# Differential attention: the per-block normalisation tail becomes a staged generator driven from the unit loop, with a deeper small-tile pool

A Trainium2 kernel in Tile, reviewed for correctness before it was run.

## The reference

~~~python
import math
import jax, jax.numpy as jnp
from jax import lax
import numpy as np
D_MODEL = 2048
BATCH = 1
SEQ = 512
DEPTH = 2
HEAD_DIM = 128
RET_HEADS = 6
RET_W = RET_HEADS * HEAD_DIM
RET_CHUNK = 128
DIFF_HEADS = 4
DIFF_QK = HEAD_DIM // 2
DIFF_W = DIFF_HEADS * HEAD_DIM
Q_BLOCK = 128
LRU_W = 768
LRU_BLOCKS = 8
LRU_BW = LRU_W // LRU_BLOCKS
CONV_W = 4
LRU_C = 8.0
D_MIX = RET_W + DIFF_W + LRU_W
SPLIT_SIZES = (RET_W, RET_W, RET_W, RET_W,
               DIFF_W, DIFF_W, DIFF_W, DIFF_W,
               LRU_W, LRU_W)
D_IN = sum(SPLIT_SIZES)
ROPE_THETA = 10000.0
EPS = 1e-6
kernel_name = "hybrid_retention_diffattn_rglru_block"
def rms_norm(x, g=None):
    x32 = x.astype(jnp.float32)
    y = x32 * lax.rsqrt(jnp.mean(x32 * x32, axis=-1, keepdims=True) + EPS)
    if g is not None:
        y = y * g.astype(jnp.float32)
    return y.astype(x.dtype)
def rope(x, positions, inv_freq):
    ang = positions.astype(jnp.float32)[..., None] * inv_freq
    cos = jnp.cos(ang)[:, :, None, :].astype(x.dtype)
    sin = jnp.sin(ang)[:, :, None, :].astype(x.dtype)
    x1, x2 = jnp.split(x, 2, axis=-1)
    return jnp.concatenate([x1 * cos - x2 * sin, x2 * cos + x1 * sin], axis=-1)
def retention(q, k, v, positions):
    B, S, H, D = q.shape
    dt = q.dtype
    inv = 1.0 / (ROPE_THETA ** jnp.linspace(0.0, 1.0, D // 2, dtype=jnp.float32))
    q = rope(q, positions, inv)
    k = rope(k, positions, inv) * (D ** -0.5)
    log_g = jnp.log1p(-jnp.power(2.0, -5.0 - jnp.arange(H, dtype=jnp.float32)))
    C = RET_CHUNK
    N = S // C
    idx = jnp.arange(C, dtype=jnp.float32)
    rel = idx[:, None] - idx[None, :]
    intra_decay = jnp.where(rel[None] >= 0,
                            jnp.exp(jnp.maximum(rel, 0.0)[None] * log_g[:, None, None]),
                            0.0).astype(dt)
    qc = q.reshape(B, N, C, H, D)
    kc = k.reshape(B, N, C, H, D)
    vc = v.reshape(B, N, C, H, D)
    scores = jnp.einsum('bnihd,bnjhd->bnhij', qc, kc) * intra_decay
    o_intra = jnp.einsum('bnhij,bnjhe->bnihe', scores, vc)
    k_w = jnp.exp((C - 1.0 - idx)[:, None] * log_g[None, :]).astype(dt)
    kv = jnp.einsum('bnjhd,bnjhe->nbhde', kc * k_w[:, :, None], vc)
    chunk_decay = jnp.exp(C * log_g)[None, :, None, None].astype(kv.dtype)
    def step(state, kv_n):
        return state * chunk_decay + kv_n, state
    _, s_prev = lax.scan(step, jnp.zeros_like(kv[0]), kv)
    q_w = jnp.exp((idx + 1.0)[:, None] * log_g[None, :]).astype(dt)
    o_cross = jnp.einsum('bnihd,nbhde->bnihe', qc * q_w[:, :, None], s_prev)
    return (o_intra + o_cross).reshape(B, S, H, D)
def diff_attention(q, k, v, positions, lam):
    B, S, H, _, DQ = q.shape
    inv = 1.0 / (ROPE_THETA ** (jnp.arange(0, DQ, 2, dtype=jnp.float32) / DQ))
    q = rope(q.reshape(B, S, H * 2, DQ), positions, inv).reshape(B, S, H, 2, DQ) * (DQ ** -0.5)
    k = rope(k.reshape(B, S, H * 2, DQ), positions, inv).reshape(B, S, H, 2, DQ)
    kpos = jnp.arange(S)
    def block(i):
        qb = lax.dynamic_slice_in_dim(q, i * Q_BLOCK, Q_BLOCK, axis=1)
        s = jnp.einsum('bqhcd,bkhcd->bhcqk', qb, k).astype(jnp.float32)
        qpos = i * Q_BLOCK + jnp.arange(Q_BLOCK)
        s = jnp.where(kpos[None, :] <= qpos[:, None], s, -jnp.inf)
        p = jax.nn.softmax(s, axis=-1)
        w = p[:, :, 0] - lam * p[:, :, 1]
        return jnp.einsum('bhqk,bkhe->bqhe', w.astype(v.dtype), v)
    o = lax.map(block, jnp.arange(S // Q_BLOCK))
    return jnp.transpose(o, (1, 0, 2, 3, 4)).reshape(B, S, H, v.shape[-1])
def rg_lru(x, conv_w, conv_b, wa, ba, wx, bx, lam):
    B, S, W = x.shape
    xp = jnp.pad(x, ((0, 0), (CONV_W - 1, 0), (0, 0)))
    xc = conv_b + xp[:, 0:S] * conv_w[0]
    for j in range(1, CONV_W):
        xc = xc + xp[:, j:j + S] * conv_w[j]
    xb = xc.reshape(B, S, LRU_BLOCKS, LRU_BW)
    r = jax.nn.sigmoid(jnp.einsum('bsnk,nkj->bsnj', xb, wa).reshape(B, S, W) + ba)
    i = jax.nn.sigmoid(jnp.einsum('bsnk,nkj->bsnj', xb, wx).reshape(B, S, W) + bx)
    log_a = (LRU_C * r.astype(jnp.float32)) * jax.nn.log_sigmoid(lam.astype(jnp.float32))
    a = jnp.exp(log_a)
    mult = jnp.sqrt(-jnp.expm1(2.0 * log_a))
    b = mult * (i * xc).astype(jnp.float32)
    def combine(left, right):
        a1, b1 = left
        a2, b2 = right
        return a1 * a2, a2 * b1 + b2
    _, h = lax.associative_scan(combine, (a, b), axis=1)
    return h.astype(x.dtype)
def setup_inputs(seed: int = 0) -> dict:
    key = jax.random.key(seed)
    ks = jax.random.split(key, 20)
    f32 = jnp.float32
    x = jax.random.normal(ks[0], (BATCH, SEQ, D_MODEL), f32)
    positions = jnp.broadcast_to(jnp.arange(SEQ, dtype=jnp.int32), (BATCH, SEQ))
    pre_norm_g = 1.0 + 0.05 * jax.random.normal(ks[1], (DEPTH, D_MODEL), f32)
    w_in = jax.random.normal(ks[2], (DEPTH, D_MODEL, D_IN), f32) * (D_MODEL ** -0.5)
    diff_lambda_q1 = 0.1 * jax.random.normal(ks[3], (DEPTH, DIFF_QK), f32)
    diff_lambda_k1 = 0.1 * jax.random.normal(ks[4], (DEPTH, DIFF_QK), f32)
    diff_lambda_q2 = 0.1 * jax.random.normal(ks[5], (DEPTH, DIFF_QK), f32)
    diff_lambda_k2 = 0.1 * jax.random.normal(ks[6], (DEPTH, DIFF_QK), f32)
    diff_subln_g = 1.0 + 0.05 * jax.random.normal(ks[7], (DEPTH, HEAD_DIM), f32)
    lru_conv_w = jax.random.normal(ks[8], (DEPTH, CONV_W, LRU_W), f32) * (CONV_W ** -0.5)
    lru_conv_b = 0.01 * jax.random.normal(ks[9], (DEPTH, LRU_W), f32)
    lru_wa = jax.random.normal(ks[10], (DEPTH, LRU_BLOCKS, LRU_BW, LRU_BW), f32) * (LRU_BW ** -0.5)
    lru_ba = 0.01 * jax.random.normal(ks[11], (DEPTH, LRU_W), f32)
    lru_wx = jax.random.normal(ks[12], (DEPTH, LRU_BLOCKS, LRU_BW, LRU_BW), f32) * (LRU_BW ** -0.5)
    lru_bx = 0.01 * jax.random.normal(ks[13], (DEPTH, LRU_W), f32)
    u = jax.random.uniform(ks[14], (DEPTH, LRU_W), f32, minval=0.9, maxval=0.999)
    s = u ** (1.0 / LRU_C)
    lru_lambda = jnp.log(s) - jnp.log1p(-s)
    w_out = jax.random.normal(ks[15], (DEPTH, D_MIX, D_MODEL), f32) * (D_MIX ** -0.5)
    post_norm_g = 1.0 + 0.05 * jax.random.normal(ks[16], (DEPTH, D_MODEL), f32)
    return {"x": x, "positions": positions, "pre_norm_g": pre_norm_g, "w_in": w_in,
            "diff_lambda_q1": diff_lambda_q1, "diff_lambda_k1": diff_lambda_k1,
            "diff_lambda_q2": diff_lambda_q2, "diff_lambda_k2": diff_lambda_k2,
            "diff_subln_g": diff_subln_g, "lru_conv_w": lru_conv_w, "lru_conv_b": lru_conv_b,
            "lru_wa": lru_wa, "lru_ba": lru_ba, "lru_wx": lru_wx, "lru_bx": lru_bx,
            "lru_lambda": lru_lambda, "w_out": w_out, "post_norm_g": post_norm_g}
def reference(x, positions, pre_norm_g, w_in, diff_lambda_q1, diff_lambda_k1,
              diff_lambda_q2, diff_lambda_k2, diff_subln_g, lru_conv_w, lru_conv_b,
              lru_wa, lru_ba, lru_wx, lru_bx, lru_lambda, w_out, post_norm_g):
    B, S, _ = x.shape
    split_idx = [int(v) for v in np.cumsum(SPLIT_SIZES)[:-1]]
    for l in range(DEPTH):
        h = rms_norm(x, pre_norm_g[l])
        proj = jnp.einsum('bsd,de->bse', h, w_in[l])
        (rq, rk, rv, rg, dq, dk, dv, dg, lx, lg) = jnp.split(proj, split_idx, axis=-1)
        ro = retention(rq.reshape(B, S, RET_HEADS, HEAD_DIM),
                       rk.reshape(B, S, RET_HEADS, HEAD_DIM),
                       rv.reshape(B, S, RET_HEADS, HEAD_DIM), positions)
        ret_out = rms_norm(ro).reshape(B, S, RET_W) * jax.nn.silu(rg)
        lam_init = 0.8 - 0.6 * math.exp(-0.3 * l)
        lam = (jnp.exp(jnp.sum(diff_lambda_q1[l] * diff_lambda_k1[l]).astype(jnp.float32))
               - jnp.exp(jnp.sum(diff_lambda_q2[l] * diff_lambda_k2[l]).astype(jnp.float32))
               + lam_init)
        do = diff_attention(dq.reshape(B, S, DIFF_HEADS, 2, DIFF_QK),
                            dk.reshape(B, S, DIFF_HEADS, 2, DIFF_QK),
                            dv.reshape(B, S, DIFF_HEADS, HEAD_DIM), positions, lam)
        diff_out = (rms_norm(do, diff_subln_g[l]) * (1.0 - lam_init)).reshape(B, S, DIFF_W) * jax.nn.silu(dg)
        lru_out = rg_lru(lx, lru_conv_w[l], lru_conv_b[l], lru_wa[l], lru_ba[l],
                         lru_wx[l], lru_bx[l], lru_lambda[l]) * jax.nn.silu(lg)
        mixed = jnp.concatenate([ret_out, diff_out, lru_out], axis=-1)
        y = jnp.einsum('bse,ed->bsd', mixed, w_out[l])
        x = x + rms_norm(y, post_norm_g[l])
    return x
_drawn_inputs = setup_inputs
def setup_inputs(seed=0):
    import zlib
    import numpy as np
    out = dict(_drawn_inputs(seed))
    spreads = {}
    factors = {'lru_ba': 49.682, 'lru_bx': 29.224}
    for name, (base, spread) in spreads.items():
        noise = np.random.default_rng([zlib.crc32(name.encode()), seed]).standard_normal(out[name].shape)
        drawn = base * np.exp(spread * noise) if base else spread * noise
        out[name] = __import__('jax').numpy.asarray(drawn.astype(out[name].dtype))
    for name, factor in factors.items():
        out[name] = (out[name] * factor).astype(out[name].dtype)
    return out
~~~

## The kernel before

This version passed the check below.

Parts that the change does not touch are left out, as marked.

~~~python
import math
from collections import deque
from itertools import chain
from contextlib import ExitStack
from fractions import Fraction
import numpy as np
import concourse.bass as bass
import concourse.tile as tile
from concourse import mybir
from concourse._compat import with_exitstack
F32 = mybir.dt.float32
F32R = mybir.dt.float32r
I32 = mybir.dt.int32
BF16 = mybir.dt.bfloat16
AF = mybir.ActivationFunctionType
ALU = mybir.AluOpType
AX = mybir.AxisListType
PSUM = bass.MemoryType.PSUM
DRAM = bass.MemoryType.DRAM
P = 128
DM = 2048
S = 512
DEPTH = 2
NK = DM // P
NT = S // P
D_MIX = 2048
RET_H = 6
DIFF_H = 4
LRU_W = 768
LRU_T = LRU_W // P
BW = 96
EPS = 1e-6
NU = 77
WBUFS = 3
NEXT, ADD, LOAD = 1, 2, 4
NWARM = 9
NPOOL = 4
LEAD, SLEAD, RLEAD, NLEAD = 4, 8, 6, 2
DEFER = 3
HP = 300
XLEAD = {0: 0, 1: 1, 2: 2, 4: 3, 5: 4, 6: 5}
C_RQ, C_RV, C_RG, C_DQ, C_DK, C_DV, C_DG, C_LX = 0, 1536, 2304, 3072, 3584, 4096, 4608, 5120
K_LRU, K_RET, K_DIFF = 0, 6, 12
PP_G, PP_CW, PP_CB, PP_BA, PP_BX, PP_LAM, PP_SUB, PP_SB, PP_N = 0, 16, 40, 46, 52, 58, 64, 65, 69
CP_INV, CP_SGN, CP_KW, CP_KD, CP_G1, CP_G2, CP_N = 0, 1, 2, 8, 14, 20, 26
CM_ID, CM_RET, CM_DIFF, CM_N = 0, 128, 256, 768
_INV_RET = [
    1065353216, 1063071321, 1061099790, 1059396409, 1057924709, 1056341746, 1054144565, 1052246229,
    1050606087, 1049189025, 1047353397, 1045237791, 1043409929, 1041830679, 1040466226, 1038387316,
    1036350251, 1034590252, 1033069632, 1031712886, 1029442674, 1027481237, 1025786578, 1024322413,
    1022704600, 1020518671, 1018630055, 1016998312, 1015588504, 1013719326, 1011614550, 1009796049,
    1008224885, 1006867417, 1004756202, 1002729568, 1000978578, 999465745, 998072996, 995814407,
    993863012, 992177030, 990720361, 989067887, 986893149, 985014201, 983390812, 981988222,
    980085658, 977991660, 976182470, 974619350, 973268833, 971125476, 969109218, 967367195,
    965862107, 964433539, 962186513, 960245111, 958567761, 957118550, 955431585, 953267991,
]
_INV_DIFF = [
    1065353216, 1061157137, 1058010522, 1054337179, 1050798235, 1047712803, 1043732615, 1040747895,
    1036831949, 1033475085, 1030116802, 1026341397, 1023510243, 1019364175, 1016180025, 1012562930,
    1008981770, 1005959600, 1001931932, 998911607, 995049016, 991652109, 988353832, 984533390,
    981668463, 977573004, 974350870, 970790693, 967166816, 964208661, 960132947, 957076594,
]
def _pieces(scale, bits, count):
    rest = Fraction(62831853071795864769252867665590057683943387987502, 10 ** 49) * scale
    unit = Fraction(2) ** int(rest).bit_length()
    out = []
    for _ in range(count):
        unit /= 2 ** bits
        q = rest // unit * unit
        rest -= q
        out.append(float(q))
    return out
class Pass:
    def __init__(self, form, wsrc, kts, banks, act, evac, defer=False):
        self.form, self.wsrc, self.kts = form, wsrc, kts
        self.banks, self.act, self.evac, self.defer = banks, act, evac, defer
class Pair:
    def __init__(self, w1, w2, act, sums, out1, out2):
        self.w, self.act, self.sums, self.out = (w1, w2), act, sums, (out1, out2)
        self.x, self.kept = {}, {}
A11_B11, A12_B21, S1_T1, S2_T2, S4_B22, S3_T3, A22_T4 = range(7)
SUM_OF = {S1_T1: 0, S2_T2: 1, S3_T3: 2, S4_B22: 3}
UNITS = [(A11_B11, c) for c in range(4)] + [
    (s, c) for both in ((S1_T1, S3_T3), (S2_T2, S4_B22), (A12_B21, A22_T4)) for c in range(4) for s in both]
@with_exitstack
def tile_hybrid_trunk(ctx, tc, x, xt, pos, ppar, lamqk, w_in, gw, w_out, postg, cp, cm, out):
    nc = tc.nc
    V, A, G, T = nc.vector, nc.scalar, nc.gpsimd, nc.tensor
    ctx.enter_context(tc.manual_schedule(engines={mybir.EngineType.SP}))
    const = ctx.enter_context(tc.tile_pool(name="const", bufs=1))
    up = ctx.enter_context(tc.tile_pool(name="up", bufs=NU))
    wp = ctx.enter_context(tc.tile_pool(name="wp", bufs=WBUFS))
    tp = ctx.enter_context(tc.tile_pool(name="tp", bufs=8))
    pb = ctx.enter_context(tc.tile_pool(name="pb", bufs=4, space=PSUM))
    pm = ctx.enter_context(tc.tile_pool(name="pm", bufs=3, space=PSUM))
    pa = ctx.enter_context(tc.tile_pool(name="pa", bufs=1, space=PSUM))
    dp = ctx.enter_context(tc.tile_pool(name="dp", bufs=1, space=DRAM))
    uid = [0]
    def nm(s):
        uid[0] += 1
        return f"{s}_{uid[0]}"
    def U(s, dt=F32):
        return up.tile([P, S], dt, tag="u", name=nm(s))
    def tiny(s, n):
        t = tp.tile([P, 32], F32, tag="tiny", name=nm(s))
        return t[:, :n]
    def SM(s):
        return pm.tile([P, S], F32, tag="sm", name=nm(s))
    x2 = x.rearrange("b s d -> (b s) d")
    out2 = out.rearrange("b s d -> (b s) d")
    xs = dp.tile([S, DM], F32, name="xs")
    cmt = const.tile([P, CM_N], F32, name="cmt")
    cpt = const.tile([P, CP_N], F32, name="cpt")
    ident = cmt[:, CM_ID:CM_ID + P]
    mret = cmt[:, CM_RET:CM_RET + P]
    pp = []
    for l in range(DEPTH):
        pp.append(const.tile([P, PP_N], F32, name=f"pp{l}"))
    nc.scalar.dma_start(pp[0], ppar[0])
    mhalf = const.tile([P, 8], F32, name="mhalf")
    G.memset(mhalf, -0.5)
    ones = const.tile([P, 1], F32, name="ones")
    G.memset(ones, 1.0)
    A.activation(ones, ones, AF.Identity)
    ones2 = const.tile([P, 1], F32, name="ones2")
    passes = []
    chunk_list = []
    chunk_tiles = {}
    steps = {}
    loaded = [0, 0, 0, 0]
    last_copy = [None]
    def load_raw(src):
        raw = wp.tile([P, 2, S], F32, tag="raw", name=nm("raw"))
        nc.sync.dma_start(raw, src.rearrange("p (k c) -> p k c", k=2))
        return raw
    def split_tiles():
        return (wp.tile([P, 2, S], F32R, tag="whi", name=nm("whi")),
                wp.tile([P, 2, S], F32R, tag="wlo", name=nm("wlo")))
    def split(hi, lo, raw):
        last_copy[0] = A.copy(hi, raw)
        V.tensor_tensor(lo, raw, hi, op=ALU.subtract)
    def load_chunk(i):
        p, c = chunk_list[i]
        yield
        yield
        if len(p.banks) < NT:
            raw = load_raw(p.wsrc[c])
        yield
        if i:
            if len(p.banks) == NT:
                raw = load_raw(p.wsrc[c])
            hi, lo = split_tiles()
            split(hi, lo, raw)
        else:
            src = p.wsrc[0].rearrange("p (k c) -> p k c", k=2)
            raw = wp.tile([P, 2, S], F32, tag="raw", name=nm("raw"))
            hi, lo = split_tiles()
            for a in range(2):
                load_xt(a)
                nc.sync.dma_start(raw[:, a:a + 1, :], src[:, a:a + 1, :])
                split(hi[:, a:a + 1, :], lo[:, a:a + 1, :], raw[:, a:a + 1, :])
        chunk_tiles[i] = (hi, lo)
        yield
    def load_unit(i):
        p, (s, c) = chunk_list[i]
        w1, w2 = p.w
        if s == A11_B11:
            src = p.x[c] = [U("wx"), U("wx")]
# ... lines 169 to 196 left out
    def ensure(i):
        for step, more in ((0, 0), (1, 0), (2, 0), (3, 0), (0, NEXT), (1, NEXT), (2, NEXT), (0, ADD), (1, ADD), (0, LOAD)):
            while loaded[step] <= min(i + more, len(chunk_list) - 1):
                n = loaded[step]
                if n not in steps:
                    steps[n] = (load_unit if isinstance(chunk_list[n][0], Pair) else load_chunk)(n)
                with tc.high_priority(HP):
                    next(steps[n])
                loaded[step] += 1
    side = deque()
    def pump(n=1):
        for _ in range(n):
            for g in list(side)[:1]:
                try:
                    next(g)
                except StopIteration:
                    side.remove(g)
    def drain():
        while side:
            pump()
    def until(done):
        while not done():
            assert side
            pump()
    cbase = [0]
    def run_pass(p):
        nb = len(p.banks)
        ps = {b: pb.tile([P, S], F32, tag="big", name=nm("big")) for b in p.banks}
# ... lines 225 to 261 left out
    def run_pair(p, begin, loads):
# ... lines 263 to 304 left out
        for n, (s, c) in enumerate(UNITS):
            if (s, c) in begin:
                task = begin[s, c]()
                if task is not None:
                    side.append(task)
            if s in SUM_OF:
                until(lambda: (SUM_OF[s], c) in p.sums.parts)
            ensure(base + n + 2)
            hi, lo = chunk_tiles.pop(base + n)
            for t in range(2):
                if c == 0:
                    ps[s, t] = pb.tile([P, S], F32, tag="big", name=nm("big"))
                for kk in range(2):
                    ah, al = (stationary(s, c, kk, part)[:, t * P:(t + 1) * P] for part in range(2))
                    for m, (wt, at) in enumerate(((hi, ah), (hi, al), (lo, ah))):
                        T.matmul(ps[s, t], lhsT=at, rhs=wt[:, kk, :], start=(c == kk == m == 0),
                                 stop=(c == 3 and kk == 1 and m == 2))
                if c == 3:
                    held[s][t] = U("held")
                    with tc.high_priority(HP):
                        A.copy(held[s][t], ps.pop((s, t)))
            if n in (11, 19, 27):
                side.append({11: join_first, 19: join_right, 27: join_left}[n]())
            if n > 11:
                next(loads)
            pump()
    class Sums:
# ... lines 332 to 339 left out
        def make(self, c):
# ... lines 341 to 346 left out
            yield
            last = None
            for n in (0, 2, 1, 3):
                t = plain[n, c] = U("sf")
                for kk in range(2):
                    cols = slice(kk * 256, (kk + 1) * 256)
                    m1, m2 = f[2 * c + kk], f[2 * c + kk + 8]
                    a11, a21, a12, a22 = m1[:, :256], m1[:, 256:], m2[:, :256], m2[:, 256:]
                    a, b = ((a21, a22), (a11, plain[0, c][:, cols]), (a11, a21), (a12, plain[1, c][:, cols]) if n == 3 else None)[n]
                    V.tensor_tensor(t[:, cols], a, b, op=ALU.subtract)
                if last is not None:
                    self.split(last, c)
                last = n
# ... lines 360 to 372 left out
    cos_r = const.tile([P, S], F32, name="cos_r")
    sin_r = const.tile([P, S], F32, name="sin_r")
    cos_d = const.tile([P, S], F32, name="cos_d")
    sin_d = const.tile([P, S], F32, name="sin_d")
    magic = 12582912.0
    def tables():
# ... lines 379 to 383 left out
        V.tensor_copy(r, pi_)
        V.tensor_scalar(r, r, cpt[:, CP_INV:CP_INV + 1], None, op0=ALU.mult)
        yield
        tau = 2.0 * math.pi
        def turns(src, unit):
            k = U("turn")
            V.tensor_scalar(k, src, 1.0 / unit, magic, op0=ALU.mult, op1=ALU.add)
            V.tensor_scalar(k, k, -magic, None, op0=ALU.add)
            return k
        def take(k, piece):
# ... lines 394 to 437 left out
    ssx = const.tile([P, NT, 4], F32, name="ssx")
    ssy = const.tile([P, NT, 4], F32, name="ssy")
    msy = const.tile([P, NT], F32, name="msy")
    rstd = const.tile([P, NT], F32, name="rstd")
    junk = const.tile([P, S], F32, name="junk")
    lamneg = const.tile([P, DEPTH], F32, name="lamneg")
    lruc = const.tile([P, DEPTH, LRU_T], F32, name="lruc")
    subg = const.tile([P, DEPTH], F32, name="subg")
    def rsqrt_mean(dst, src, n, w):
        t = tiny("ms", w)
        V.tensor_scalar(t, src, 1.0 / n, EPS, op0=ALU.mult, op1=ALU.add)
        G.tensor_tensor(dst, t, mhalf[:, :w], op=ALU.pow)
    def layer_params(l):
        lam_init = 0.8 - 0.6 * math.exp(-0.3 * l)
        lq = U("lq")
        nc.sync.dma_start(lq[:, :256], lamqk[l].partition_broadcast(P))
        d = tiny("dots", 2)
        for j in range(2):
            V.tensor_tensor(lq[:, 256 + 64 * j:320 + 64 * j], lq[:, 128 * j:128 * j + 64],
                            lq[:, 128 * j + 64:128 * j + 128], op=ALU.mult)
            V.tensor_reduce(d[:, j:j + 1], lq[:, 256 + 64 * j:320 + 64 * j], op=ALU.add, axis=AX.X)
        yield
        two = tiny("two", 8)
        V.memset(two, 2.0)
        log2e = 1.4426950408889634
        V.tensor_scalar(d, d, log2e, None, op0=ALU.mult)
        e = tiny("e", 2)
        G.tensor_tensor(e, two[:, :2], d, op=ALU.pow)
        yield
        V.tensor_tensor(lamneg[:, l:l + 1], e[:, 1:2], e[:, 0:1], op=ALU.subtract)
        V.tensor_scalar(lamneg[:, l:l + 1], lamneg[:, l:l + 1], -lam_init, None, op0=ALU.add)
        V.tensor_scalar(subg[:, l:l + 1], pp[l][:, PP_SUB:PP_SUB + 1], 1.0 - lam_init, None, op0=ALU.mult)
        lam = pp[l][:, PP_LAM:PP_LAM + LRU_T]
        na = tiny("na", LRU_T)
        V.tensor_scalar(na, lam, -1.0, None, op0=ALU.mult)
        V.tensor_tensor(na, na, lam, op=ALU.min)
        V.tensor_scalar(na, na, log2e, None, op0=ALU.mult)
        u = tiny("u", LRU_T)
        G.tensor_tensor(u, two[:, :LRU_T], na, op=ALU.pow)
        yield
        den = tiny("den", LRU_T)
        V.tensor_scalar(den, u, 2.0, None, op0=ALU.add)
        V.reciprocal(den, den)
        V.tensor_tensor(u, u, den, op=ALU.mult)
        s2 = tiny("s2", LRU_T)
        V.tensor_tensor(s2, u, u, op=ALU.mult)
        acc = tiny("acc", LRU_T)
        V.tensor_scalar(acc, s2, 1.0 / 19, 1.0 / 17, op0=ALU.mult, op1=ALU.add)
        for n in (15, 13, 11, 9, 7, 5, 3, 1):
            V.tensor_tensor(acc, acc, s2, op=ALU.mult)
            V.tensor_scalar(acc, acc, 1.0 / n, None, op0=ALU.add)
        V.tensor_tensor(acc, acc, u, op=ALU.mult)
        mn = tiny("mn", LRU_T)
        V.tensor_scalar(mn, lam, 0.0, None, op0=ALU.min)
        V.scalar_tensor_tensor(acc, acc, -2.0, mn, op0=ALU.mult, op1=ALU.add)
        V.tensor_scalar(lruc[:, l, :], acc, 8.0, None, op0=ALU.mult)
        yield
    def layer_rstd(st):
        ss = tiny("ss", NT)
        V.tensor_reduce(ss, ssx, op=ALU.add, axis=AX.X)
        rsqrt_mean(rstd, ss, DM, NT)
        yield
        ps = SM("rsb")
        for tb in range(NT):
            rb = tp.tile([P, P], F32, tag="rb", name=nm("rb"), bufs=2)
            V.tensor_copy(rb, rstd[:, tb:tb + 1].to_broadcast([P, P]))
            T.transpose(ps[:, tb * P:(tb + 1) * P], rb, ident)
        st["rsb"] = U("rsb")
        V.tensor_copy(st["rsb"], ps)
        yield
    prepared = [False]
    def lead(n):
        for _ in range(n):
            yield
    def ready():
        prepared[0] = True
        yield
    def wait_ready():
        while not prepared[0]:
            yield
    def scale_tables(st):
        yield from wait_ready()
        for name, table in (("cos_d", cos_d), ("sin_d", sin_d), ("cos_r", cos_r), ("sin_r", sin_r)):
            st[name] = U(name)
            V.tensor_tensor(st[name], table, st["rsb"], op=ALU.mult)
            if name[0] == "s":
                yield
        st["turned"] = 0
    def rope(st, raw, dst, key, kind):
        while st["turned"] is None:
            yield
        t2 = U("rt2")
        if kind == "ret":
            cos, sin = st["cos_r"], st["sin_r"]
            swaps, w = ((0, 64), (64, 0)), 64
        else:
            cos, sin = st["cos_d"], st["sin_d"]
            swaps, w = ((0, 32), (32, 0), (64, 96), (96, 64)), 32
        for a, b in swaps:
            V.tensor_tensor(t2[b:b + w, :], raw[a:a + w, :], sin[a:a + w, :], op=ALU.mult)
            if w == 32 and a == 32:
                yield
        V.tensor_tensor(raw, raw, cos, op=ALU.mult)
        V.tensor_tensor(raw, raw, t2, op=ALU.add)
        st["turned"] += 1
        if st["turned"] == 8:
            del st["cos_d"], st["sin_d"]
        elif st["turned"] == 20:
            del st["cos_r"], st["sin_r"]
        if kind == "ret":
            dst[key] = raw
        yield
        if kind != "ret":
            yield from stack(st, raw, key, kind)
    def stack(st, nat, h, kind):
        lo_, hi_ = slice(0, 64), slice(64, 128)
        s0, s1 = U("st", F32R), U("st", F32R)
        if kind == "dq":
            A.copy(s0[lo_, :], nat[lo_, :])
            A.copy(s1[hi_, :], nat[hi_, :])
            V.tensor_tensor(s0[hi_, :], nat[lo_, :], s0[lo_, :], op=ALU.subtract)
            V.tensor_tensor(s1[lo_, :], nat[hi_, :], s1[hi_, :], op=ALU.subtract)
            st["dqs"][h] = (s0, s1)
        else:
            A.copy(s0[lo_, :], nat[lo_, :])
            A.copy(s1[hi_, :], nat[hi_, :])
            A.copy(s0[hi_, :], nat[lo_, :])
            A.copy(s1[lo_, :], nat[hi_, :])
            k0, k1 = U("kl", F32R), U("kl", F32R)
            G.memset(k0[hi_, :].bitcast(F32), 0.0)
            G.memset(k1[lo_, :].bitcast(F32), 0.0)
            V.tensor_tensor(k0[lo_, :], nat[lo_, :], s0[lo_, :], op=ALU.subtract)
            V.tensor_tensor(k1[hi_, :], nat[hi_, :], s1[hi_, :], op=ALU.subtract)
            st["dks"][h] = (s0, s1, k0, k1)
        yield
    def evac_rope(st, ps, dst, key, kind):
        raw = U("qk")
        A.copy(raw, ps)
        side.append(rope(st, raw, dst, key, kind))
    def diff_attention(l, st):
        dv = st["dv"]
        st["dod"] = {}
        units = [(i, h) for i in range(NT) for h in range(DIFF_H)]
        s0s, s1s, wts, accs, pws = {}, {}, {}, {}, {}
        def stage_a(i, h):
            n = (i + 1) * P
            if h == 0:
                s0s[i] = tiny("s0", 4)
                s1s[i] = tiny("s1", 4)
            mx = tiny("mx", 2)
            prob = []
            sc = []
            for c in range(2):
                ps = SM("sc")
                sc.append(ps)
                blk = slice(i * P, (i + 1) * P)
                qs, ks, kl = st["dqs"][h][c], st["dks"][h][c], st["dks"][h][2 + c]
                T.matmul(ps[:, :n], lhsT=qs[:, blk], rhs=ks[:, :n], start=True, stop=False)
                T.matmul(ps[:, :n], lhsT=qs[:, blk], rhs=kl[:, :n], start=False, stop=True)
            for c in range(2):
                V.tensor_tensor_reduce(out=sc[c][:, :n], in0=sc[c][:, :n],
                                       in1=cmt[:, CM_DIFF + S - n:CM_DIFF + S], scale=1.0, scalar=-3e38,
                                       op0=ALU.add, op1=ALU.max, accum_out=mx[:, c:c + 1])
            V.tensor_scalar(mx, mx, -0.125, None, op0=ALU.mult)
            for c, sums in ((0, s0s[i]), (1, s1s[i])):
                p = U("pr")
                A.activation(p[:, :n], sc[c][:, :n], AF.Exp, bias=mx[:, c:c + 1], scale=0.125,
                             accum_out=sums[:, h:h + 1])
                prob.append(p)
            cc = tiny("cc", 1)
            V.reciprocal(cc, s1s[i][:, h:h + 1])
            V.scalar_tensor_tensor(cc, cc, lamneg[:, l:l + 1], s0s[i][:, h:h + 1], op0=ALU.mult, op1=ALU.mult)
            V.scalar_tensor_tensor(prob[0][:, :n], prob[1][:, :n], cc, prob[0][:, :n], op0=ALU.mult, op1=ALU.add)
            pws[i, h] = prob[0]
        def stage_b(i, h):
            n = (i + 1) * P
            w = pws.pop((i, h))
            ps = SM("wT")
            for kb in range(i + 1):
                T.transpose(ps[:, kb * P:(kb + 1) * P], w[:, kb * P:(kb + 1) * P], ident)
            wt = U("wT")
            A.copy(wt[:, :n], ps[:, :n])
            wts[i, h] = wt
        def stage_c(i, h):
            if h == 0:
                accs[i] = pa.tile([P, S], F32, tag="acc", name=nm("acc"))
            wt = wts.pop((i, h))
            for kb in range(i + 1):
                T.matmul(accs[i][:, h * P:(h + 1) * P], lhsT=wt[:, kb * P:(kb + 1) * P],
                         rhs=dv[kb][:, h * P:(h + 1) * P], start=(kb == 0), stop=(kb == i))
            if h == DIFF_H - 1:
                o = U("dod")
                V.tensor_copy(o, accs[i])
                sq = U("dsq")
                A.activation(sq, accs[i], AF.Square)
                ss = tiny("dss", 4)
                V.tensor_reduce(ss, sq.rearrange("p (h e) -> p h e", h=DIFF_H), op=ALU.add, axis=AX.X)
                r0 = tiny("r0", 4)
                V.reciprocal(r0, s0s[i])
                V.tensor_tensor(ss, ss, r0, op=ALU.mult)
                V.tensor_tensor(ss, ss, r0, op=ALU.mult)
                f = tiny("df", 4)
                rsqrt_mean(f, ss, P, 4)
                V.tensor_tensor(f, f, r0, op=ALU.mult)
                o3 = o.rearrange("p (h e) -> p h e", h=DIFF_H)
                V.tensor_tensor(o3, o3, f[:, :, None].to_broadcast([P, DIFF_H, P]), op=ALU.mult)
                st["dod"][i] = o
        A.activation(ones2, ones, AF.Exp)
        yield
        for n in range(len(units) + 2):
            if n < len(units):
                stage_a(*units[n])
            if 0 <= n - 1 < len(units):
                stage_b(*units[n - 1])
            if 0 <= n - 2 < len(units):
                stage_c(*units[n - 2])
            yield
            if n < 4 or units[min(n, 15)][0] >= 2:
                yield
    def evac_dv(st):
        def f(tb, ps):
            t = U("dv")
            A.activation(t, ps, AF.Identity, scale=rstd[:, tb:tb + 1])
            st["dv"][tb] = t
        return f
    def silu_gate(ps, tb, width, name):
        s = U(name)
        A.activation(s[:, :width], ps, AF.Sigmoid, scale=rstd[:, tb:tb + 1])
        return s
    def evac_dg(st):
        def f(tb, ps):
            s = silu_gate(ps, tb, S, "dgs")
            V.scalar_tensor_tensor(s, ps, rstd[:, tb:tb + 1], s, op0=ALU.mult, op1=ALU.mult)
            st["dg"][tb] = s
        return f
    def diff_final(l, st):
        for tb in range(NT):
            V.tensor_tensor(st["dod"][tb], st["dod"][tb], st["dg"][tb], op=ALU.mult)
        yield
        for h in range(DIFF_H):
            ps = SM("dT")
            for tb in range(NT):
                T.transpose(ps[:, tb * P:(tb + 1) * P], st["dod"][tb][:, h * P:(h + 1) * P], ident)
            hi, lo = U("mhi", F32R), U("mlo", F32R)
            A.activation(hi, ps, AF.Identity, scale=subg[:, l:l + 1])
            V.scalar_tensor_tensor(lo, ps, subg[:, l:l + 1], hi, op0=ALU.mult, op1=ALU.subtract)
            st["mix"][K_DIFF + h] = (hi, lo)
            yield
    def lru_half(l, st, hf):
        pr = pp[l]
        wts = []
        for g in range(2):
            raw, hi, lo = U("gwr"), U("gwh", F32R), U("gwl", F32R)
            nw = 4 * BW
            nc.sync.dma_start(raw[:BW, :nw], gw[l, hf, g])
            A.copy(hi[:BW, :nw], raw[:BW, :nw])
            V.tensor_tensor(lo[:BW, :nw], raw[:BW, :nw], hi[:BW, :nw], op=ALU.subtract)
            wts.append((hi, lo))
        yield
        xc, xh, xl = [], [], []
        x4h, x4l = U("x4h", F32R), U("x4l", F32R)
        for j in range(3):
            t = 3 * hf + j
            lx = st["lx"][t]
            cw = [pr[:, PP_CW + 4 * t + q:PP_CW + 4 * t + q + 1] for q in range(4)]
            c = U("xc")
            V.tensor_scalar(c, lx, cw[3], pr[:, PP_CB + t:PP_CB + t + 1], op0=ALU.mult, op1=ALU.add)
            for q in (2, 1, 0):
                d = 3 - q
                V.scalar_tensor_tensor(c[:, d:], lx[:, :S - d], cw[q], c[:, d:], op0=ALU.mult, op1=ALU.add)
            h = U("xh", F32R)
            A.copy(h, c)
            A.copy(x4h[32 * j:32 * j + 32, :], c[BW:P, :])
            lo = U("xl", F32R)
            V.tensor_tensor(lo[:BW, :], c[:BW, :], h[:BW, :], op=ALU.subtract)
            V.tensor_tensor(x4l[32 * j:32 * j + 32, :], c[BW:P, :], h[BW:P, :], op=ALU.subtract)
            xc.append(c), xh.append(h), xl.append(lo)
            yield
        xh.append(x4h), xl.append(x4l)
        gates = [[U("gt") for _ in range(3)] for _ in range(2)]
        for g in range(2):
            wh, wl = wts[g]
            for b in range(4):
                ps = SM("gate")
                cols = slice(b * BW, (b + 1) * BW)
                for n, (wt, at) in enumerate(((wh, xh[b]), (wh, xl[b]), (wl, xh[b]))):
                    T.matmul(ps[:BW, :], lhsT=wt[:BW, cols], rhs=at[:BW, :], start=(n == 0), stop=(n == 2))
                if b < 3:
                    bcol = (PP_BA, PP_BX)[g] + 3 * hf + b
                    A.activation(gates[g][b][:BW, :], ps[:BW, :], AF.Sigmoid, bias=pr[:BW, bcol:bcol + 1])
                else:
                    bcol = PP_SB + 2 * g + hf
                    for j in range(3):
                        A.activation(gates[g][j][BW:P, :], ps[32 * j:32 * j + 32, :], AF.Sigmoid,
                                     bias=pr[32 * j:32 * j + 32, bcol:bcol + 1])
# ... lines 733 to 736 left out
        for j in range(3):
# ... lines 738 to 745 left out
            V.scalar_tensor_tensor(a2, a2, 1.0, th, op0=ALU.add, op1=ALU.mult)
            nms.append(a2), as_.append(a)
            yield
        for j in range(3):
# ... lines 750 to 781 left out
    def ret_head(l, st, h):
# ... lines 783 to 791 left out
        V.scalar_tensor_tensor(sT.rearrange("p (n i) -> p n i", n=NT), ps.rearrange("p (n i) -> p n i", n=NT),
                               cpt[:, CP_KW + h:CP_KW + h + 1], mret[:, None, :].to_broadcast([P, NT, P]),
                               op0=ALU.mult, op1=ALU.mult)
        kn = U("kn")
# ... lines 796 to 809 left out
        for n in range(NT):
            T.matmul(po[:, n * P:(n + 1) * P], lhsT=sT[:, n * P:(n + 1) * P], rhs=v[:, n * P:(n + 1) * P],
                     start=True, stop=(n == 0))
            if n:
                T.matmul(po[:, n * P:(n + 1) * P], lhsT=q[:, n * P:(n + 1) * P],
                         rhs=sst[:, (n - 1) * P:n * P], start=False, stop=True)
        sq = U("rsq")
        A.activation(sq, po, AF.Square)
        ss = tiny("rss", 4)
        V.tensor_reduce(ss, sq.rearrange("p (n e) -> p n e", n=NT), op=ALU.add, axis=AX.X)
        V.tensor_scalar(ss, ss, cpt[:, CP_G2 + h:CP_G2 + h + 1], EPS, op0=ALU.mult, op1=ALU.add)
        f = tiny("rf", 4)
        G.tensor_tensor(f, ss, mhalf[:, :4], op=ALU.pow)
        V.tensor_scalar(f, f, cpt[:, CP_G1 + h:CP_G1 + h + 1], None, op0=ALU.mult)
        o = U("ro")
        V.tensor_tensor(o.rearrange("p (n e) -> p n e", n=NT), po.rearrange("p (n e) -> p n e", n=NT),
                        f[:, :, None].to_broadcast([P, NT, P]), op=ALU.mult)
        st["ro"][h] = o
        del st["rq"][h], st["rk"][h], st["rv"][h]
# ... lines 829 to 846 left out
    def evac_rvg(st, items):
        def f(tb, ps):
# ... lines 849 to 852 left out
            for j, (kind, h) in enumerate(items):
# ... lines 854 to 858 left out
                if kind == "v":
                    if j % 2:
                        A.activation(dst, src, AF.Identity, scale=rstd[:, tb:tb + 1])
                    else:
                        V.tensor_scalar(dst, src, rstd[:, tb:tb + 1], None, op0=ALU.mult)
                else:
                    V.scalar_tensor_tensor(dst, src, rstd[:, tb:tb + 1], s[:, j * P - g0:(j + 1) * P - g0],
# ... lines 866 to 884 left out
    def out_y(l, st, n):
        def f(tb, src):
            A.activation(junk, src, AF.Square, accum_out=ssy[:, tb, n:n + 1])
            y = st["y"][tb, n] = U("y") if n in (0, 3) else src
            if n == 3:
                ms = tiny("sy", 1)
                V.scalar_tensor_tensor(ms, ssy[:, tb, 3:4], 1.0 / DM, msy[:, tb:tb + 1], op0=ALU.mult, op1=ALU.add)
                st["ry"][tb] = tiny("ry", 1)
                G.tensor_tensor(st["ry"][tb], ms, mhalf[:, :1], op=ALU.pow)
            V.tensor_tensor(y, src, st["pg"][n], op=ALU.mult)
            if n < 3 and all((tb, m) in st["y"] for m in range(3)):
                ss = tiny("sy", 1)
                V.tensor_reduce(ss, ssy[:, tb, :3], op=ALU.add, axis=AX.X)
                V.tensor_scalar(msy[:, tb:tb + 1], ss, 1.0 / DM, EPS, op0=ALU.mult, op1=ALU.add)
            if n == 3 and l == DEPTH - 1:
                for q in range(4):
                    finish(l, st, tb, q)
            elif n == 3:
                if tb % 2:
                    for q in range(4):
                        for t in (tb - 1, tb):
                            finish(l, st, t, q)
                    side.append(squares(st, (tb - 1, tb)))
        return f
    def finish(l, st, tb, n):
# ... lines 910 to 912 left out
        dst = out2 if last else xs
        eng = nc.sync if last and tb >= 2 else nc.gpsimd
        eng.dma_start(dst[tb * P:(tb + 1) * P, n * S:(n + 1) * S], y)
        if not last:
            hn = st["next"]["h"]
            ps = SM("hT")
            for j in range(4):
# ... lines 920 to 928 left out
    def new_state():
        return {k: {} for k in ("h", "dq", "dk", "dqs", "dks", "dv", "dg", "lx", "lg", "lh", "rq", "rk", "rv", "rg", "ro",
                                "mix", "mf", "y", "ry", "xr", "pg")} | {"turned": None}
    states = [new_state() for _ in range(DEPTH)]
    for l in range(DEPTH - 1):
        states[l]["next"] = states[l + 1]
    allk = list(range(NK))
    layer_passes = []
    for l in range(DEPTH):
        st = states[l]
        W = w_in[l]
# ... lines 940 to 976 left out
        WO = w_out[l]
        st["sums"] = Sums(st["mf"], st["mix"])
        seq.append((Pass("B", WO[0], allk, tbs, st["mix"], out_y(l, st, 0)), []))
        seq.append((Pair(WO[1], WO[2], st["mix"], st["sums"], out_y(l, st, 1), out_y(l, st, 2)), []))
        for g in ([0, 1], [2, 3]):
            seq.append((Pass("B", WO[3], allk, g, st["mix"], out_y(l, st, 3)), []))
        layer_passes.append(seq)
        for p, _ in seq:
            passes.append(p)
            for u in UNITS if isinstance(p, Pair) else range(len(p.kts) // 2):
                chunk_list.append((p, u))
    st = states[0]
    xts = {}
# ... lines 990 to 998 left out
    def start_norm():
        nc.sync.dma_start(cmt, cm)
        acc = {}
        for k in range(NK):
            j = int(k % NPOOL == 1)
            sq = U("xsq")
            with tc.high_priority(HP):
                A.activation(sq, xts[k], AF.Square)
                if j in acc:
                    (V, G)[j].tensor_tensor(acc[j], acc[j], sq, op=ALU.add)
                else:
                    acc[j] = sq
            if k % 2:
                yield
# ... lines 1013 to 1021 left out
    warm = const.tile([P, S], BF16, name="warm")
# ... lines 1023 to 1027 left out
    for k in range(NK):
        if k % 2 == 0 and k // 2 in XLEAD:
            ensure(XLEAD[k // 2])
        if k > 1:
            load_xt(k)
        start_h(k)
    for l in range(DEPTH):
        st = states[l]
        if l == 0:
            side.append(chain(start_norm(), lead(LEAD), tables(), layer_params(0), layer_params(1), ready(), scale_tables(st)))
        else:
            side.append(chain(lead(RLEAD), layer_rstd(st), scale_tables(st)))
        for i, (p, tasks) in enumerate(layer_passes[l]):
            if i == 13:
                drain()
                side.append(st["sums"].all())
            if i in (13, 15):
                load_gain(l, st, 0 if i == 13 else 3)
# ... lines 1046 to 1050 left out
            for t in tasks:
                side.append(t())
def _constants():
    f32 = np.float32
# ... lines 1055 to 1061 left out
    sc = P ** -0.5
    cp[:, CP_KW:CP_KW + 6] = np.exp(-(idx[:, None] + 1.0) * lg[None, :]) * sc
    cp[:, CP_KD:CP_KD + 6] = np.exp((P - 1.0 - idx[:, None]) * lg[None, :]) * sc
    cp[:, CP_G1:CP_G1 + 6] = np.exp((idx[:, None] + 1.0) * lg[None, :])
    cp[:, CP_G2:CP_G2 + 6] = np.exp(2.0 * (idx[:, None] + 1.0) * lg[None, :]) / P
    cm = np.zeros((P, CM_N), f32)
    cm[:, CM_ID:CM_ID + P] = np.eye(P)
    i = np.arange(P)
    cm[:, CM_RET:CM_RET + P] = (i[None, :] >= i[:, None])
    cm[:, CM_DIFF + 384:CM_DIFF + 512] = np.where(i[None, :] <= i[:, None], 0.0, -1e30)
    return cp, cm
def _lru_order():
# ... lines 1074 to 1093 left out
def _gate_blocks(inp):
    w = np.stack([np.asarray(inp["lru_wa"]), np.asarray(inp["lru_wx"])], axis=1)
    w = w.reshape(DEPTH, 2, 2, 4, BW, BW)
    return w.transpose(0, 2, 1, 4, 3, 5).reshape(DEPTH, 2, 2, BW, 4 * BW)
# ... lines 1098 to 1101 left out
def kernel(**inputs):
# ... lines 1103 to 1109 left out
    rows = np.concatenate([D_MIX - LRU_W + lru, np.arange(D_MIX - LRU_W)])
    lam = np.concatenate([np.asarray(inputs[f"diff_lambda_{n}"]) for n in ("q1", "k1", "q2", "k2")], axis=1)
    arrays = {
        "in_x": x,
# ... lines 1114 to 1126 left out
    args = [nc.dram_tensor(k, v.shape, mybir.dt.from_np(v.dtype), kind="ExternalInput").ap()
            for k, v in arrays.items()]
    args.append(nc.dram_tensor("out_0", (1, S, DM), F32, kind="ExternalOutput").ap())
# ... lines 1130 to 1134 left out
~~~

## The change

When a query block's four heads are finished, the normalisation chain (row reduction, reciprocal, mean-square, power on GpSimd, final scale) used to be emitted at once inside `stage_c`. It now lives in `stage_d`, a generator whose pieces are emitted on later trips of the unit loop. The in-order Vector queue then has attention work of the next block between the GpSimd power and the multiply that needs it. The `tiny` pool grows from 8 to 12 slots to cover the longer lives of the small statistics tiles.

~~~diff
--- before.py
+++ after.py
@@ -89,9 +89,9 @@
     ctx.enter_context(tc.manual_schedule(engines={mybir.EngineType.SP}))
     const = ctx.enter_context(tc.tile_pool(name="const", bufs=1))
     up = ctx.enter_context(tc.tile_pool(name="up", bufs=NU))
     wp = ctx.enter_context(tc.tile_pool(name="wp", bufs=WBUFS))
-    tp = ctx.enter_context(tc.tile_pool(name="tp", bufs=8))
+    tp = ctx.enter_context(tc.tile_pool(name="tp", bufs=12))
     pb = ctx.enter_context(tc.tile_pool(name="pb", bufs=4, space=PSUM))
     pm = ctx.enter_context(tc.tile_pool(name="pm", bufs=3, space=PSUM))
     pa = ctx.enter_context(tc.tile_pool(name="pa", bufs=1, space=PSUM))
     dp = ctx.enter_context(tc.tile_pool(name="dp", bufs=1, space=DRAM))
@@ -577,9 +577,9 @@
     def diff_attention(l, st):
         dv = st["dv"]
         st["dod"] = {}
         units = [(i, h) for i in range(NT) for h in range(DIFF_H)]
-        s0s, s1s, wts, accs, pws = {}, {}, {}, {}, {}
+        s0s, s1s, wts, accs, pws, ends = {}, {}, {}, {}, {}, deque()
         def stage_a(i, h):
             n = (i + 1) * P
             if h == 0:
                 s0s[i] = tiny("s0", 4)
@@ -629,20 +629,25 @@
                 o = U("dod")
                 V.tensor_copy(o, accs[i])
                 sq = U("dsq")
                 A.activation(sq, accs[i], AF.Square)
-                ss = tiny("dss", 4)
-                V.tensor_reduce(ss, sq.rearrange("p (h e) -> p h e", h=DIFF_H), op=ALU.add, axis=AX.X)
-                r0 = tiny("r0", 4)
-                V.reciprocal(r0, s0s[i])
-                V.tensor_tensor(ss, ss, r0, op=ALU.mult)
-                V.tensor_tensor(ss, ss, r0, op=ALU.mult)
-                f = tiny("df", 4)
-                rsqrt_mean(f, ss, P, 4)
-                V.tensor_tensor(f, f, r0, op=ALU.mult)
-                o3 = o.rearrange("p (h e) -> p h e", h=DIFF_H)
-                V.tensor_tensor(o3, o3, f[:, :, None].to_broadcast([P, DIFF_H, P]), op=ALU.mult)
-                st["dod"][i] = o
+                ends.append(stage_d(i, o, sq))
+        def stage_d(i, o, sq):
+            yield
+            ss = tiny("dss", 4)
+            V.tensor_reduce(ss, sq.rearrange("p (h e) -> p h e", h=DIFF_H), op=ALU.add, axis=AX.X)
+            r0 = tiny("r0", 4)
+            V.reciprocal(r0, s0s[i])
+            V.tensor_tensor(ss, ss, r0, op=ALU.mult)
+            V.tensor_tensor(ss, ss, r0, op=ALU.mult)
+            f = tiny("df", 4)
+            rsqrt_mean(f, ss, P, 4)
+            yield
+            V.tensor_tensor(f, f, r0, op=ALU.mult)
+            o3 = o.rearrange("p (h e) -> p h e", h=DIFF_H)
+            V.tensor_tensor(o3, o3, f[:, :, None].to_broadcast([P, DIFF_H, P]), op=ALU.mult)
+            st["dod"][i] = o
+            yield
         A.activation(ones2, ones, AF.Exp)
         yield
         for n in range(len(units) + 2):
             if n < len(units):
@@ -650,11 +655,17 @@
             if 0 <= n - 1 < len(units):
                 stage_b(*units[n - 1])
             if 0 <= n - 2 < len(units):
                 stage_c(*units[n - 2])
+            if ends and next(ends[0], ends) is ends:
+                ends.popleft()
             yield
             if n < 4 or units[min(n, 15)][0] >= 2:
                 yield
+        while ends:
+            if next(ends[0], ends) is ends:
+                ends.popleft()
+            yield
     def evac_dv(st):
         def f(tb, ps):
             t = U("dv")
             A.activation(t, ps, AF.Identity, scale=rstd[:, tb:tb + 1])
~~~

## The check

The check is the build for the chip, then a run in the instruction-level simulator with its race detector on. The run must end, and the outputs must be finite and agree with the reference within bounds. The ways it can end:

A. it passes
B. a data race: two accesses to the same memory (SBUF, PSUM or DRAM) that nothing orders, a PSUM bank conflict among them
C. a semaphore race: a wait that different increments can meet, or an increment or clear that is not ordered with a wait and can change what the wait sees
D. deadlock or hang: instructions wait on each other for ever, whether the build finds the cycle, the simulator stops, or the run times out
E. NaN or inf turns up in an output or on the way
F. wrong values: finite, but they differ from the reference by more than the check allows
G. a read of memory that was never written or still holds another tile's data, or an access out of bounds
H. the build refuses the kernel: no space, an operand or instruction that the hardware rules do not allow, or a check of the builder such as low-precision accumulation
I. the chip stops the program with an error

## The review, before the run

**Generator protocol.** `next(ends[0], ends) is ends` uses the deque as the exhaustion sentinel. `stage_d` yields only `None`, so the test is true only at exhaustion. `stage_c` stays a plain function.

**Trip count.**
- Block i reaches `h == DIFF_H - 1` in `stage_c` at n = 4i+5.
- On that trip `stage_d` is appended and advanced to its empty first yield.
- The reduction and power come at 4i+6, the scale and `st["dod"][i] = o` at 4i+7, and exhaustion with `popleft` at 4i+8.
- The next append is at 4i+9, so at most one end is pending.
- Block 3 is appended at n = 17, the last trip of `range(18)`. The closing `while ends:` loop then runs its remaining pieces, so all four `dod` entries are set before `diff_attention` returns.

**Consumer order.** `diff_final` reads all four `st["dod"][tb]`. `pump` advances only `list(side)[:1]`, so a task queued behind `diff_attention` starts after it is exhausted. The `drain()` at pass 13 empties the queue before the output passes read `st["mix"]`. Three extra yields therefore postpone later tasks in the same layer but leave nothing behind.

**Data in flight.**
- `accs[i]` is still read by `V.tensor_copy(o, accs[i])` and the Square inside `stage_c`. The single `pa` buffer frees as before, ahead of `stage_c(i+1, 0)` at 4i+6.
- `s0s[i]` is complete after `stage_a(i, 3)` at 4i+3 and is read at 4i+6. Block i+1 writes a separate tile.
- `r0`, `f`, `o` and `sq` are separate tiles held by the generator. Tile orders the GpSimd power against the later Vector multiply.

**`tiny` slots.** The worst trip is 4i+6. `s0s[i+1]`, `s1s[i+1]`, `s0s[i]`, `dss`, `r0`, `df` and `ms` make about seven; `mx` and `cc` are dead by then. At 4i+7 the live set is `s0`, `s1`, `r0`, `f`, `mx` and `cc`, which is six. `s1s[i]` ends at 4i+3. Twelve slots are ample, and first writes follow code order.

**SBUF space.** The pool change adds 4 × 128 B = 512 B per partition.
- `up` is 77 × 2048 = 157696 B and `wp` is 9 × 4096 = 36864 B.
- `tp` becomes 1536 + 1024 = 2560 B.
- The visible `const` tiles are about 15.5 KB with 32-byte padding: `cmt` 3072, four tables 8192, `junk` 2048, `warm` 1024, and the small ones.
- The sum is near 212,580 B. The Trainium skill's SBUF page puts usable space at about 208 KiB, or 212,992 B. It fits with roughly 400 B to spare, unless hidden lines hold further constants.

**`u` slots: least trust.** `dsq` now survives one more trip, so trip 4i+6 holds one more 2 KB tile while `stage_a` writes its two `pr` tiles. If the pool were exactly full there, `pr` would wait on `dsq`. `dsq` would wait on `dss`, which follows `cc` in the `tiny` order, and `cc` needs `pr`. That would be a slot deadlock at build.

The resident set there is large: probably 32 tiles of `h`, 24 of `dqs` and `dks`, 4 of `dv`, plus working tiles and tiles evacuated by concurrent passes. The pass order is not shown, so the exact peak cannot be counted. The extra drain yields come after the 24 query and key tiles are dead. The later Pair phase is traced after the drain and is unchanged.

**PSUM.** The `sm`, `big` and `acc` allocations and the `start`/`stop` flags are unchanged. No new engine touches a bank.

**Numerics and initialisation.** The operations, operands and order within a block are the same. `dss`, `r0` and `df` are fully written over their four columns before being read. No operand changes dtype, and no new instruction form appears.

Chances: A 0.80, B 0.01, C 0.005, D 0.10, E 0.01, F 0.015, G 0.01, H 0.045, I 0.005.

Forecast: A

## The result

The version deadlocked.

~~~text
DeadlockException: Deadlock detected!
Tile pr_432_2350 (needed by I-2351, InstActivation from kernel.py::604) is waiting for a slot of tag 'u' of pool 'up' (bufs=77); all of that tag's slots are held by cos_r_196_1135, dod_371_2102, dod_418_2294, dsq_419_2296, dv_109_514, dv_110_528, dv_111_542, dv_112_556, hhi_15_146, hhi_18_152, hhi_24_164, hhi_27_170, hhi_30_176, hhi_33_182, hhi_39_194, hhi_42_200, hhi_48_212, hhi_51_218, hhi_57_230, hhi_60_236, hhi_63_242, hhi_66_248, hhi_7_130, hhi_9_134, hlo_10_135, hlo_16_147, hlo_19_153, hlo_25_165, hlo_28_171, hlo_31_177, hlo_34_183, hlo_40_195, hlo_43_201, hlo_49_213, hlo_52_219, hlo_58_ [cut]
Tile sc_445_2408 (needed by I-2409, InstMatmult from kernel.py::595) is waiting for a slot of tag 'sm' of pool 'pm' (bufs=3); all of that tag's slots are held by sc_430_2342, sc_444_2405, wT_434_2356.
Tile whi_469_2498 (needed by I-2500, InstTensorCopy from kernel.py::140) is waiting for a slot of tag 'whi' of pool 'wp' (bufs=3); all of that tag's slots are held by whi_421_2300, whi_424_2312, whi_456_2439.
Tile big_453_2435 (needed by I-2455, InstMatmult from kernel.py::239) is waiting for a slot of tag 'big' of pool 'pb' (bufs=4); all of that tag's slots are held by big_322_1896, big_323_1897, big_451_2433, big_452_2434.
Tile raw_508_2689 (needed by I-2690, InstDMACopy from kernel.py::134) is waiting for a slot of tag 'raw' of pool 'wp' (bufs=3); all of that tag's slots are held by raw_468_2496, raw_481_2558, raw_497_2628.
If the tiles on a line above must be live at the same time, raise bufs= for their tag or give some of them another tag.
  line 1141, in kernel: with tile.TileContext(nc) as tc:
~~~

## The repair

A later version passed the same check. Against the failing version:

~~~diff
--- before.py
+++ after.py
@@ -626,19 +626,18 @@
                 T.matmul(accs[i][:, h * P:(h + 1) * P], lhsT=wt[:, kb * P:(kb + 1) * P],
                          rhs=dv[kb][:, h * P:(h + 1) * P], start=(kb == 0), stop=(kb == i))
             if h == DIFF_H - 1:
                 o = U("dod")
                 V.tensor_copy(o, accs[i])
                 sq = U("dsq")
                 A.activation(sq, accs[i], AF.Square)
                 ends.append(stage_d(i, o, sq))
         def stage_d(i, o, sq):
-            yield
             ss = tiny("dss", 4)
             V.tensor_reduce(ss, sq.rearrange("p (h e) -> p h e", h=DIFF_H), op=ALU.add, axis=AX.X)
             r0 = tiny("r0", 4)
             V.reciprocal(r0, s0s[i])
             V.tensor_tensor(ss, ss, r0, op=ALU.mult)
             V.tensor_tensor(ss, ss, r0, op=ALU.mult)
             f = tiny("df", 4)
             rsqrt_mean(f, ss, P, 4)
             yield
~~~

## Why

The fault is the first `yield` of `stage_d`, which has no work in front of it. It moves the only reader of `dsq`, `V.tensor_reduce(ss, sq.rearrange(...))`, past the next trip's `stage_a`.

**Which trip.** The holder list shows two `dod` tiles, `dod_371` and `dod_418`. They stay live until `diff_final`, so `dod_418` and `dsq_419` belong to block i = 1, written at trip n = 4·1+5 = 9.

One whole trip takes at least eight consecutive names: `mx`, two `sc`, two `pr`, `cc` and two `wT`. The names 420 to 427 include `whi_421` and `whi_424`, so no trip fits there. The next trip, n = 10, then counts as `mx` 428, `sc` 429 and 430, `pr` 431 and 432, `cc` 433, PSUM `wT` 434 and SBUF `wT` 435. `pr_432` is therefore the second `pr` of `stage_a(2, 2)`.

**Code order.**
1. `dsq_419` is written (trip 9).
2. The end is appended and advanced only to its empty `yield`.
3. The Exp activation writes `pr_432` and the row sum for `s1s` (I-2351, trip 10).
4. `cc_433` is written by `V.reciprocal(cc, s1s[i][:, h:h + 1])`.
5. Later in the same trip, `dss` is first written by the reduction that reads `dsq_419`.

**The cycle.**
- `pr_432`, the waiter, needs a slot of tag `u`, and all 77 are held, one of them by the earlier `dsq_419`.
- `dsq_419` is released only after the reduction into `dss`.
- `dss` shares the tag `tiny` with `cc_433`, and tiles of one tag are first written in code order, so `dss` waits for `cc_433`.
- `cc_433` needs the sum that I-2351 produces, and I-2351 waits for `pr_432`.

No line of the message reports `tiny` as short of slots. Order blocks `dss`, so twelve slots help no more than eight.

**Other lines of the message.** The `sm` line is a consequence. `sc_430` is read by the stuck I-2351, and `wT_434` must be copied into the `u` tile `wT_435`, which comes behind `pr_432` in tag order. The `big`, `whi` and `raw` lines fit a projection pass stalled behind later `u` tiles, but the evidence does not trace them.

**Why the version before passed.** The reduction stood in `stage_c`, directly after the Square of trip 9. The yields inside `stage_d` do not reach the outer generator, so through the unit loop the order of `u` tiles is the same in both versions. What changed for tag `u` is how long `dsq` lives and what its release depends on.

**The repair.** It deletes that one `yield`. The `next(ends[0], ends)` of trip 4i+5 then emits the reduction, the reciprocal and the power at once, ahead of the next trip's `pr` and `cc`. `dsq` can be released without anything of that next trip, so the cycle is gone, not merely hidden. The later version passed.

The second `yield` still defers the final multiply and is harmless there: that multiply works in place on `o` and takes no new `u` slot. The repair leaves `bufs=12`, the `ends` deque and the closing `while ends:` loop untouched, so none of them alone is the cause.

**Not settled.** The holder list is cut, so it cannot be checked that every other holder also needs work behind `pr_432`. Raising `NU` to 78, as the tool's hint suggests, is not run. It would cost 2048 B per partition, and the review estimated about 400 B free.

## On a chip

This version never reaches a chip: the tool message shows the exception raised at `with tile.TileContext(nc) as tc:`, while slots are being assigned during the build. No program was produced that could run, so nothing shown speaks of harm on the hardware.

## The review in hindsight

The review named the cause exactly: "`pr` would wait on `dsq`. `dsq` would wait on `dss`, which follows `cc` in the `tiny` order, and `cc` needs `pr`. That would be a slot deadlock at build." It also named `u` as the place of least trust, yet gave D 0.10 and forecast A.

The step that went wrong was the weighing. The full-pool condition was treated as unlikely because "the exact peak cannot be counted". The exact peak does depend on lines left out, but the visible lines pointed towards a full pool. `NU = 77` is an odd number that looks hand-fitted. The review's own sum left "roughly 400 B to spare", less than one 2048 B slot. Nearly every `[P, S]` working tile in SBUF that the printed lines show shares the tag `u`.

The other half of the argument needed no peak. Before the change, the release of `dsq` depended on nothing of a later trip. After the change it depended on the next trip's `pr` through `cc`. The empty first `yield`, which the review noticed, bought that dependence while holding a 2 KB tile. In a pool that looks fitted to the space, that should have raised D well above 0.10.

"Twelve slots are ample" was right about the count but has no bearing on this fault, where order is what blocks.

## What to carry to other kernels

When a change postpones the last reader of a pooled tile, list the tiles of the same tag that are now first written before that reader. Then ask whether the reader depends on any of them, including through the first-write order of another tag. If it does, a pool that is full at that point can deadlock, unless another holder can be released without the waiting tile, and more slots for the small tag do not help when order blocks it. Check which part of a chain keeps a scarce slot longer when it is deferred: here the repair kept the reduction in the trip that wrote `dsq`, while the final in-place multiply, on a tile that stays live until `diff_final` anyway, could move.
